# A change to a kernel

A Trainium2 kernel in raw Bass. Each change is traced through the code before it is run; then its result is given, and at the end why.

## The inputs

From the reference program:

~~~python
D_MODEL = 1024
BATCH = 1
SEQ = 512
DEPTH = 2
N_MIXERS = 2
N_ATTN_LAYERS = (DEPTH + 1) // 2
N_RWKV_LAYERS = DEPTH // 2
HEAD_DIM = 64
N_HEADS = D_MODEL // HEAD_DIM
N_META = 16
BLOCK = 128
D_FF = ((-(-8 * D_MODEL // 3)) + 255) // 256 * 256
DECAY_LORA = max(32, int(round(1.8 * D_MODEL ** 0.5 / 32)) * 32)
AAA_LORA = max(32, int(round(1.8 * D_MODEL ** 0.5 / 32)) * 32)
MV_LORA = max(32, int(round(1.3 * D_MODEL ** 0.5 / 32)) * 32)
GATE_LORA = max(32, int(round(0.6 * D_MODEL ** 0.8 / 32)) * 32)
RMS_EPS = 1e-6
GN_EPS = 64e-5
L2_EPS = 1e-12
kernel_name = 'hybrid_stickbreak_rwkv7_block'
_drawn_inputs = setup_inputs
def setup_inputs(seed: int = 0) -> dict:
    key = jax.random.key(seed)
    ks = jax.random.split(key, 32)
    D, H, N, F = D_MODEL, N_HEADS, HEAD_DIM, D_FF
    NA, NR = N_ATTN_LAYERS, N_RWKV_LAYERS
    def nrm(k, shape, scale):
        return jax.random.normal(k, shape, jnp.float32) * scale
    return {
        'x': nrm(ks[0], (BATCH, SEQ, D), 1.0),
        'meta_tokens': nrm(ks[1], (N_META, D), 1.0),
        'attn_norm': 1.0 + nrm(ks[2], (NA, D), 0.05),
        'w_qkv': nrm(ks[3], (NA, D, 3 * D), D ** -0.5),
        'w_o_attn': nrm(ks[4], (NA, D, D), D ** -0.5),
        'rwkv_norm': 1.0 + nrm(ks[5], (NR, D), 0.05),
        'rwkv_mu': jax.random.uniform(ks[6], (NR, 6, D), jnp.float32),
        'w_rkv': nrm(ks[7], (NR, 3, D, D), D ** -0.5),
        'w_o_rwkv': nrm(ks[8], (NR, D, D), D ** -0.5),
        'w0': jax.random.uniform(ks[9], (NR, D), jnp.float32, minval=-6.5, maxval=-1.5),
        'w1': nrm(ks[10], (NR, D, DECAY_LORA), D ** -0.5),
        'w2': nrm(ks[11], (NR, DECAY_LORA, D), DECAY_LORA ** -0.5),
        'a0': nrm(ks[12], (NR, D), 0.1),
        'a1': nrm(ks[13], (NR, D, AAA_LORA), D ** -0.5),
        'a2': nrm(ks[14], (NR, AAA_LORA, D), AAA_LORA ** -0.5),
        'v0': 1.0 + nrm(ks[15], (NR, D), 0.1),
        'v1': nrm(ks[16], (NR, D, MV_LORA), D ** -0.5),
        'v2': nrm(ks[17], (NR, MV_LORA, D), MV_LORA ** -0.5),
        'g1': nrm(ks[18], (NR, D, GATE_LORA), D ** -0.5),
        'g2': nrm(ks[19], (NR, GATE_LORA, D), GATE_LORA ** -0.5),
        'k_k': 0.85 + nrm(ks[20], (NR, D), 0.05),
        'k_a': 1.0 + nrm(ks[21], (NR, D), 0.05),
        'r_k': nrm(ks[22], (NR, H, N), 0.1),
        'ln_x_w': 1.0 + nrm(ks[23], (NR, D), 0.05),
        'ln_x_b': nrm(ks[24], (NR, D), 0.01),
        'ffn_norm': 1.0 + nrm(ks[25], (DEPTH, D), 0.05),
        'w_ffn_in': nrm(ks[26], (DEPTH, D, 2 * F), D ** -0.5),
        'w_ffn_out': nrm(ks[27], (DEPTH, F, D), F ** -0.5),
        'final_norm': 1.0 + nrm(ks[28], (D,), 0.05),
    }
def setup_inputs(seed=0):
    import zlib
    import numpy as np
    out = dict(_drawn_inputs(seed))
    spreads = {}
    factors = {'w1': 2.951,
     'w2': 2.902,
     'a0': 3.776,
     'v0': 72.452,
     'k_k': 2.712,
     'ln_x_w': 2.853,
     'ln_x_b': 8.0,
     'v1': 2.739,
     'v2': 2.753}
    for name, (base, spread) in spreads.items():
        noise = np.random.default_rng([zlib.crc32(name.encode()), seed]).standard_normal(out[name].shape)
        drawn = base * np.exp(spread * noise) if base else spread * noise
        out[name] = jnp.asarray(drawn.astype(out[name].dtype))
    for name, factor in factors.items():
        out[name] = (out[name] * factor).astype(out[name].dtype)
    return out
~~~

## The kernel

This version passes the check below. Parts that the changes do not touch are left out, as marked.

~~~python
import math
import concourse.bass as bass
from concourse import mybir
from concourse.alu_op_type import AluOpType as ALU
from contextlib import ExitStack
F32 = mybir.dt.float32
F32R = mybir.dt.float32r
ACT = mybir.ActivationFunctionType
ds = bass.ds
P = 128
D = 1024
T = 528
META = 16
SEQ = T - META
KT = D // P
HALF = T // 2
# ... lines 17 to 19 left out
H = 16
# ... lines 21 to 25 left out
C = 64
CHUNKS = -(-T // C)
TP = CHUNKS * C
# ... lines 29 to 48 left out
def setup(nc, d, ctx):
# ... lines 50 to 52 left out
    k.sb = lambda name, shape, dt=F32: ctx.enter_context(nc.sbuf_tensor(name, shape, dt))
# ... lines 54 to 57 left out
    k.heads, k.incl, k.strict, k.eye = (
        k.sb(n, [P, P if n == "heads" else C]) for n in ("heads", "incl", "strict", "eye"))
# ... lines 60 to 68 left out
    k.psg = ctx.enter_context(nc.psum_tensor("psg", [P, 4, 512], F32))
    k.psx = ctx.enter_context(nc.psum_tensor("psx", [P, 4, 512], F32))
# ... lines 71 to 84 left out
def vcol(k, name, which=0):
# ... lines 86 to 88 left out
    rows, _, cols = src.shape
# ... lines 90 to 112 left out
    k.t0, k.half = t0, (T - t0) // 2
# ... lines 114 to 123 left out
PAIRS = H // 2
# ... lines 125 to 129 left out
class Attention:
# ... lines 131 to 152 left out
        b.rows = area.tile("rows", [P, 2, P])
# ... lines 154 to 195 left out
    def scalar(self, act):
        k, d, b, nc = self.k, self.d, self.b, self.k.nc
        gain = vcol(k, 'attn_norm')
        for n, (name, which) in enumerate(VECTORS):
# ... lines 200 to 251 left out
        for p in range(PAIRS):
            last = p == PAIRS - 1
# ... lines 254 to 279 left out
    def vector(self, dve):
# ... lines 281 to 289 left out
        def evict(i, c):
            cols = slice(c * HALF, c * HALF + HALF)
            ps = self.banks(i)[c]
            if c == 0:
                dve.wait_ge(self.half_d.h, i + 1)
            else:
                dve.wait_ge(k.unit_done[i % 2].h, i // 2 + 1)
            freed = self.half_r if c == 0 else k.psum_free[i % 2]
            p, which = i // 3, i % 3
            if which == 0:
                nc.vector.scalar_tensor_tensor(b.q[:, cols], ps, HD ** -0.5, k.rstd[:, cols], ALU.mult,
                                               ALU.mult).then_inc(freed.h, 1)
            elif which == 1:
                nc.vector.tensor_tensor(b.kk[:, cols], ps, k.rstd[:, cols], ALU.mult).then_inc(freed.h, 1)
            else:
                if p and c == 0:
                    dve.wait_ge(self.v_saved.h, 16 * p)
                nc.vector.tensor_tensor(b.v[:, cols], ps, k.rstd[:, cols], ALU.mult).then_inc(freed.h, 1)
# ... lines 308 to 358 left out
        for p in range(PAIRS):
            last = p == PAIRS - 1
# ... lines 361 to 444 left out
    def tensor(self, pe, out):
        k, b, nc = self.k, self.b, self.k.nc
        mm = nc.tensor.matmul
# ... lines 448 to 464 left out
        def half(i, c, tiles=range(KT)):
# ... lines 466 to 472 left out
        def z(p):
# ... lines 474 to 486 left out
            for hp, ps in enumerate((k.psg, k.psx)):
                for bank, col, width, key, t0 in PIECES[:3]:
                    skip = t0 - key * P
                    size = min(width, P - skip)
# ... lines 491 to 517 left out
        def turn_v(p):
            self.wait_freed(pe, 3 * p + 2)
            pe.wait_ge(self.att_r.h, 4 * p + 2)
            for g in range(5):
                size = P if g < 4 else META
# ... lines 523 to 614 left out
    for half in range(2):
        w_in, w_out = d['w_ffn_in'][n], d['w_ffn_out'][n]
        out.append(Gemm(columns(w_in, (0, KT), lambda i, j, half=half: j * FT + half * FHALF + i), KT, FHALF,
                        fresh=fresh and half == 0))
# ... lines 619 to 635 left out
    for c, (at, size) in enumerate(spans):
# ... lines 637 to 644 left out
class Mlp:
    def __init__(self, k, n, wo, stages, nxt, first):
        self.k, self.n, self.nxt, self.tail, self.first = k, n, nxt, n == 1, first
        self.u0 = 2 * k.bodies
        self.spans = [(0, HALF), (HALF, HALF)] if n == 0 else [(META, SEQ)]
        self.t0 = self.spans[0][0]
        self.size = self.spans[0][1]
        self.gain = vcol(k, 'ffn_norm', n)
        self.srcs = [(wo.src(m // 2, m % 2), KT) for m in range(KT)]
        for half in range(2):
# ... lines 655 to 684 left out
    def wait_done(self, eng, i):
        u = self.u0 + i
        eng.wait_ge(self.k.unit_done[u % 2].h, u // 2 + 1)
# ... lines 688 to 690 left out
    def freed(self, i):
        return self.k.psum_free[(self.u0 + i) % 2].h
# ... lines 693 to 723 left out
        for half in range(2):
# ... lines 725 to 741 left out
    def vector(self, dve, b):
# ... lines 743 to 760 left out
        def low(m):
            dve.wait_ge(self.xh_r.h, m + 1)
            nc.vector.scalar_tensor_tensor(b.x_lo[:, m, self.t0:T], k.res[:, m, self.t0:T], self.gain(m),
                                           b.x_hi[:, m, self.t0:T].bitcast(F32), ALU.mult,
                                           ALU.subtract).then_inc(self.xl_r.h, 1)
        def residual(i, m):
            self.wait_done(dve, i)
            if self.n == 0 and i == 0:
                row = k.res[:, m, :]
                nc.vector.tensor_tensor(row[:, 0:HALF], row[:, 0:HALF], self.bank(i, 0), ALU.add)
                nc.vector.tensor_tensor(row[:, HALF:T], row[:, HALF:T], self.bank(i, 1), ALU.add).then_inc(self.freed(i), 1)
                return
            if self.n == 0 and i == 1:
                row = self.cols(k.res[:, m, :])
                nc.vector.tensor_tensor(row, row, k.psx[:, 0:2, 0:HALF], ALU.add).then_inc(self.freed(i), 1)
                return
            row = self.cols(k.res[:, m, :])
            nc.vector.tensor_tensor(row, row, self.psum(i % 2), ALU.add).then_inc(self.freed(i), 1)
        def residual_half(i, m, c):
            self.wait_done(dve, i)
            row = k.res[:, m, c * HALF:c * HALF + HALF]
            nc.vector.tensor_tensor(row, row, self.bank(i, c), ALU.add).then_inc(self.freed(i), 1)
# ... lines 783 to 813 left out
        for half in range(2):
            for r in range(FHALF):
# ... lines 816 to 819 left out
                nc.vector.tensor_tensor(self.cols(b.gate), self.psum(0), self.cols(k.rstd), ALU.mult)\
                    .then_inc(self.freed(g), 1)
# ... lines 822 to 828 left out
                nc.vector.tensor_tensor(self.cols(b.up), self.psum(1), self.cols(k.rstd), ALU.mult)\
                    .then_inc(self.freed(g + 1), 1)
# ... lines 831 to 836 left out
                if r == FHALF - 1:
                    dve.wait_ge(self.mh_r.h, c + 1)
                    nc.vector.tensor_tensor(b.mid_lo[:, r, self.t0:T], b.up[:, self.t0:T],
                                            b.mid_hi[:, r, self.t0:T].bitcast(F32), ALU.subtract).then_inc(self.ml_r.h, 1)
# ... lines 841 to 858 left out
    def tail_scalar(self, act, b):
        k, nc = self.k, self.k.nc
        nc.scalar.preload_act_table_set("natural_log_exp_and_others")
        for m in range(KT):
# ... lines 863 to 868 left out
            if m == 4:
                act.wait_ge(self.turned.h, 1)
                for g in range(GROUPS):
                    nc.scalar.activation(b.tok[:, g, 0:D // 2], k.psx[:, g, :], ACT.Copy).then_inc(self.copied.h, 1)
# ... lines 873 to 883 left out
        k, nc, first = self.k, self.k.nc, self.nxt
# ... lines 885 to 958 left out
    def gpsimd(self, pool, b):
# ... lines 960 to 965 left out
        for half in range(2):
            for r in range(FHALF - 1):
                c = half * FHALF + r
                pool.wait_ge(self.mh_r.h, c + 1)
                nc.gpsimd.tensor_tensor(b.mid_lo[:, r, self.t0:T], b.up[:, self.t0:T],
                                        b.mid_hi[:, r, self.t0:T].bitcast(F32), ALU.subtract).then_inc(self.ml_r.h, 1)
    def tensor(self, pe, b):
# ... lines 973 to 978 left out
        def products(i, rows, x_hi, x_lo, count, spans=None):
# ... lines 980 to 986 left out
        for half in range(2):
# ... lines 988 to 1008 left out
            for m in range(2 * KT if halved else KT):
                i = self.out_unit(half, m)
                u = begin(i)
                spans = [m // KT] if halved else range(len(self.spans))
# ... lines 1013 to 1034 left out
        k, (at, size) = self.k, self.spans[c]
# ... lines 1036 to 1042 left out
        k, first = self.k, self.first
# ... lines 1044 to 1083 left out
    mids, rows = Area(k.nc, r.base + 4 * arr, r.put_base), Area(k.nc, r.base + 2 * arr, r.base + 3 * arr)
# ... lines 1085 to 1090 left out
    def at(name, shape, offset, dt=F32):
# ... lines 1092 to 1121 left out
    for n, (first, second, rank) in LORA.items():
# ... lines 1123 to 1128 left out
    for n, which in (('r', 0), ('k', 1), ('v_big', 2)):
# ... lines 1130 to 1136 left out
class Area:
    def __init__(self, nc, at, end):
        self.nc, self.at, self.end = nc, at, end
    def tile(self, name, shape, dt=F32):
        size = 4
        for n in shape[1:]:
            size *= n
        at = -(-self.at // 32) * 32
        assert at + size <= self.end, name
        self.at = at + size
# ... lines 1147 to 1151 left out
R_UNITS = (23, 25, 26, 27, 28, 29, 30, 31)
FRONT_UNITS = 32
MIX_V, MIX_W, MIX_K, MIX_G, MIX_A, MIX_R = (KT * n for n in range(6))
class Front:
    def __init__(self, k, d, r, mus, lora, u0):
        self.k, self.d, self.r, self.u0 = k, d, r, u0
# ... lines 1158 to 1161 left out
        for first, second, name in ((V1, V2, 'v'), (W1, W2, 'w'), (A1, A2, 'a')):
# ... lines 1163 to 1179 left out
    def dest(self, n):
# ... lines 1181 to 1184 left out
        return r.b_hi[:, m, :], low[:, m, PAD:TP]
    def wait_done(self, eng, i):
        u = self.u0 + i
        eng.wait_ge(self.k.unit_done[u % 2].h, u // 2 + 1)
    def wait_freed(self, eng, i):
        u = self.u0 + i
# ... lines 1191 to 1196 stand in the diff
        eng.wait_ge((self.odd_r if m % 2 else self.even_r).h, c * KT // 2 + m // 2 + 1)
    def cols(self, c, skip=0):
        return slice(c * HALF + skip, c * HALF + HALF + skip)
    def normalize_half(self, dve, m, c):
# ... lines 1201 to 1203 left out
        k.nc.vector.scalar_tensor_tensor(r.xn[:, m, self.cols(c, 1)], k.res[:, m, self.cols(c)], vcol(k, 'rwkv_norm')(m),
                                         k.rstd[:, self.cols(c)], ALU.mult, ALU.mult).then_inc(self.xn_r.h, 1)
    def part_half(self, act, m, c):
# ... lines 1207 to 1209 left out
        self.k.nc.scalar.activation(self.r.tmp[m][:, self.cols(c)], self.r.xn[:, m, self.cols(c, 1)], ACT.Copy,
                                    scale=self.r.omu[:, self.omu[0], m:m + 1]).then_inc(self.part_r.h, 1)
    def mix_half(self, dve, m, c):
        if m == 0 and c == 0:
            dve.wait_ge(self.pads_r.h, 1)
# ... lines 1215 to 1222 left out
    def low_half(self, dve, m, c):
        hi, lo = self.dest(m)
        dve.wait_ge(self.hi_r.h, KT * c + m + 1)
        self.k.nc.vector.tensor_tensor(lo[:, self.cols(c)], self.r.tmp[m][:, self.cols(c)], hi[:, self.cols(c)].bitcast(F32),
                                       ALU.subtract).then_inc((self.odd_r if m % 2 else self.even_r).h, 1)
# ... lines 1228 to 1241 left out
    def high(self, act, n):
        if n == MIX_W:
            act.wait_ge(self.spilled.h, 16)
        if n in (MIX_K, MIX_G, MIX_A, MIX_R):
            self.wait_done(act, {MIX_K: V_UNITS[-1], MIX_G: W1, MIX_A: G1 + 1, MIX_R: K_UNITS[-1]}[n])
        act.wait_ge(self.mix_r.h, KT + n + 1)
        self.k.nc.scalar.activation(self.dest(n)[0], self.r.tmp[n % AHEAD][:], ACT.Copy).then_inc(self.hi_r.h, 1)
# ... lines 1249 to 1253 left out
    def sync(self, sp):
# ... lines 1255 to 1257 left out
        for i in range(2, FRONT_UNITS):
            unit_load(k, sp, self.u0 + i, self.srcs[i], KT)
            if i == 3:
                sp.dma_start(r.kk_in[:, :, PAD:TP], k.v_first).then_inc(self.vf_in.h, 16)
    def scalar(self, act):
        k, r, nc = self.k, self.r, self.k.nc
        def second(which, out, bias):
            for m in range(KT):
# ... lines 1266 to 1269 left out
                nc.scalar.activation(real(out, m), k.psx[:, 2 * (m % 2):2 * (m % 2) + 2, 0:HALF], ACT.Sigmoid,
                                     bias=bias(m)).then_inc(self.turn_r.h, 1)
        def evict(out, units, m):
            self.wait_done(act, units[m])
            nc.scalar.activation(real(out, m), halves(k, (self.u0 + units[m]) % 2), ACT.Copy)\
                .then_inc(self.freed(units[m]), 1)
        def hidden(i, rank, index):
# ... lines 1277 to 1282 stand in the diff
                                 halves(k, (self.u0 + G1 + j) % 2)[0:G_HALF], ACT.Sigmoid).then_inc(self.freed(G1 + j), 1)
        def k_evict(m):
            act.wait_ge(self.v_step.h, 2 * m + 1)
            evict(r.kk_in, K_UNITS, m)
        def square(m):
# ... lines 1288 to 1290 left out
            nc.scalar.activation(r.sq[m % 2][:].rearrange("p (a b) -> p a b", a=2), real(r.kk_in, m), ACT.Square,
                                 scale=vcol(k, 'k_k')(m)).then_inc(self.sq_r.h, 1)
        def key_scale(m):
# ... lines 1294 to 1296 left out
            nc.scalar.activation(r.ka[m % 2], r.aa[:, m, PAD:TP], ACT.Identity, scale=vcol(k, 'k_a')(m),
                                 bias=r.omka[:, m:m + 1]).then_inc(self.ka_r.h, 1)
        def parts(first, last):
            for n in range(first, last + 1):
# ... lines 1301 to 1333 left out
        nc.scalar.activation(r.hid[:].rearrange("p (a b) -> p a b", a=2), halves(k, (self.u0 + W1) % 2)[0:C],
                             ACT.Tanh).then_inc(self.freed(W1), 1)
        self.weights_hi(act, 12)
        self.wait_freed(act, W1)
        nc.scalar.activation(r.hid_hi[:], r.hid[:], ACT.Copy).then_inc(self.hid_h.h, 1)
# ... lines 1339 to 1378 left out
        highs(44, 47)
        square(7)
# ... lines 1381 to 1387 stand in the diff
        nc.scalar.activation(r.n16[:], r.n16[:], ACT.Sqrt).then_inc(self.root_r.h, 1)
        key_scale(0)
        key_scale(1)
        self.weights_hi(act, 27)
# ... lines 1392 to 1408 stand in the diff
        nc.scalar.preload_act_table_set("natural_log_exp_and_others")
# ... lines 1410 to 1418 stand in the diff
            for n in ns:
                self.mix(dve, n)
# ... lines 1421 to 1424 left out
        def v_evict(m):
            i = V_UNITS[m]
            j, out = (self.u0 + i) % 2, real(r.vv, m)
            self.wait_done(dve, i)
            dve.wait_ge(self.turn_r.h, m + 1)
            nc.vector.tensor_tensor(out, real(r.kk_in, m), halves(k, j), ALU.subtract).then_inc(self.v_step.h, 1)
            dve.wait_ge(self.v_step.h, 2 * m + 1)
            nc.vector.tensor_tensor(out, out, real(r.rr, m), ALU.mult).then_inc(self.v_step.h, 1)
            dve.wait_ge(self.v_step.h, 2 * m + 2)
            nc.vector.tensor_tensor(out, out, halves(k, j), ALU.add).then_inc(self.freed(i), 1)
        def hidden_low(i, rank, index):
            dve.wait_ge(self.hid_h.h, index + 1)
            nc.vector.tensor_tensor(r.hid_lo[0:rank, :].rearrange("p (a b) -> p a b", a=2),
                                    halves(k, (self.u0 + i) % 2)[0:rank],
                                    r.hid_hi[0:rank, :].bitcast(F32).rearrange("p (a b) -> p a b", a=2),
                                    ALU.subtract).then_inc(self.freed(i), 1)
# ... lines 1441 to 1497 left out
        nc.vector.tensor_tensor(r.hid_lo[:], r.hid[:], r.hid_hi[:].bitcast(F32), ALU.subtract).then_inc(self.hid_l.h, 1)
# ... lines 1499 to 1503 left out
        mixed(28, 29)
        self.weights_lo(dve, 16)
# ... lines 1506 to 1512 stand in the diff
        mixed(32, 33, 34, 35)
        self.weights_lo(dve, 19)
# ... lines 1515 to 1528 left out
        nc.vector.tensor_scalar(r.n16[:].rearrange("p (a b) -> p a b", a=2), k.psx[0:H, 0:2, 0:HALF], 1e-24, None,
# ... lines 1530 to 1541 left out
        nc.vector.tensor_tensor(r.ghid_lo, r.ghid[:], r.ghid_hi[:].bitcast(F32), ALU.subtract)
# ... lines 1543 to 1550 left out
        self.weights_lo(dve, 31)
        key_unit(6)
        key_unit(7)
# ... lines 1554 to 1560 stand in the diff
        k, r, nc = self.k, self.r, self.k.nc
        n = VECTORS.index(('k_a', 0))
        at = VECTORS.index(('mu', 0))
# ... lines 1564 to 1585 left out
        nc.gpsimd.memset(r.xn[:, :, 0:1], 0.0).then_inc(self.pads_r.h, 1)
        pool.wait_ge(self.rs_r.h, 2)
# ... lines 1588 to 1594 stand in the diff
        for m in range(KT):
            pool.wait_ge(self.kk_r.h, 2 * m + 1)
            pool.wait_ge(self.ka_r.h, m + 1)
            done = nc.gpsimd.tensor_tensor(r.aa[:, m, PAD:TP], r.aa[:, m, PAD:TP], r.xn[:, m, PAD:TP], ALU.mult)
# ... lines 1599 to 1602 left out
        pool.wait_ge(self.kk_r.h, 2 * KT)
        nc.gpsimd.tensor_tensor(r.ch.bk[:, :, 0, :], r.aa[:, :, 0:C], r.ch.w_inv[:], ALU.mult)
# ... lines 1605 to 1611 stand in the diff
            pe.wait_ge(k.psum_free[u % 2].h, u // 2 + 1)
            return u % 2
# ... lines 1614 to 1635 stand in the diff
            j = u % 2
            pe.wait_ge(k.lo_ready[j].h, u // 2 + 1)
            pe.sem_inc(k.psum_free[j].h, 1)
            for m in range(KT):
# ... lines 1640 to 1642 left out
                for half in range(2):
                    cols = slice(half * HALF, half * HALF + HALF)
                    for a, (w, x) in enumerate(((k.w_hi, r.hid_hi), (k.w_hi, r.hid_lo), (k.w_lo, r.hid_hi))):
                        done = nc.tensor.matmul(k.psx[:, 2 * (m % 2) + half, 0:HALF], w[j][0:rank, m, :], x[0:rank, cols],
# ... lines 1647 to 1732 left out
        rows = slice(C * hp, C * hp + C)
# ... lines 1734 to 1750 left out
HC = C // 2
# ... lines 1752 to 1755 left out
def chunk_stage(k, r, g2, wo):
    nc = k.nc
    with ExitStack() as tmp:
# ... lines 1759 to 1761 left out
        ch = r.ch
        ch.state = sb("state", [P, KT, C])
        ar, bkt = [ch.ar0, sb("ar1", [P, KT, 2, C])], [sb(f"bkt{q}", [P, KT, 2, C]) for q in range(2)]
        uv, arm = ([sb(f"{n}{q}", [P, H, C]) for q in range(2)] for n in ("uv", "arm"))
        xt, av = ([sb(f"{n}{q}", [P, KT, C]) for q in range(2)] for n in ("xt", "av"))
        w_end = [sb(f"w_end{q}", [P, KT, 1]) for q in range(2)]
        bk, akm = ch.bk, sb("akm", [P, H, C])
        low, xs, wt = (sb(n, [P, KT, C]) for n in ("low", "xs", "wt"))
# ... lines 1770 to 1783 left out
        a_ps, l_ps, wy_ps, s_ps = bank[1], bank[3], bank[3], bank[6]
        dt_ps, dx_ps, t_ps = (k.psg[:, n, 0:KT * HC].rearrange("p (m c) -> p m c", c=HC) for n in range(3))
        first_s_ps, first_t_ps = (k.psx[:, n, 0:KT * HC].rearrange("p (m c) -> p m c", c=HC) for n in (2, 3))
        pair_ps, u_ps = k.psx[:, 0:2, :], k.psx[:, 2:4, :]
# ... lines 1788 to 1806 left out
        def chunk(t, c):
            return t[:, :, ds(c * C, C)]
# ... lines 1809 to 1814 left out
        u0 = 2 * k.bodies
        with nc.Block() as block:
# ... lines 1817 to 1827 left out
            def _(act):
                def decays(n):
                    nc.scalar.activation(ch.w_ext[:, :, 1:C + 1], chunk(r.gs, n), ACT.Exp, scale=DECAY)
                    nc.scalar.activation(ch.w_inv[:], chunk(r.gs, n), ACT.Exp, scale=-DECAY).then_inc(exps.h, 1)
                def copy_v(n):
                    nc.scalar.activation(vc[:, :, 1, :], chunk(r.vv, n), ACT.Copy).then_inc(vc_r.h, 1)
                def eyes(p):
                    nc.scalar.activation(block_cols_of_pairs(xt[p][:], 1, 0).rearrange("p m g w -> p m (g w)"),
                                         over_pairs(ch.eye[:].rearrange("p (g two) -> p g two", two=2)[:, :, 0]), ACT.Copy)
                    nc.scalar.activation(block_cols_of_pairs(xs[:], 1, 1).rearrange("p m g w -> p m (g w)"),
                                         over_pairs(ch.eye[:].rearrange("p (g two) -> p g two", two=2)[:, :, 1]),
                                         ACT.Copy).then_inc(eye_r.h, 1)
                def step(c, q, chain, prep, ahead):
                    n, p = c + 1, 1 - q
                    if prep:
                        act.wait_ge(lps.h, n + 1)
                        nc.scalar.activation(low[:], l_ps, ACT.Copy).then_inc(low_r.h, 1)
                        act.wait_ge(tb_d.h, n + 1)
                        nc.scalar.activation(bkt[p][:].rearrange("p m a c -> p (m a) c"),
                                             pair_ps.rearrange("p b (m c) -> p (b m) c", c=C),
                                             ACT.Copy).then_inc(bkt_r.h, 1)
                        act.wait_ge(tv_d.h, n + 1)
                        nc.scalar.activation(uv[p][C:P, :, :].rearrange("p (two m) c -> p m two c", two=2),
                                             pair_ps[C:P].rearrange("p b (m two c) -> p (b m) two c", two=2, c=C), ACT.Copy)\
                            .then_inc(uvv_r.h, 1)
                    if chain:
                        act.wait_ge(u_d.h, c + 1)
                        nc.scalar.activation(uv[q][0:C, :, :], u_ps[0:C].rearrange("p b (m c) -> p (b m) c", c=C),
                                             ACT.Copy).then_inc(u_r.h, 1)
                    if prep:
                        if c > 0:
                            act.wait_ge(state_r.h, c)
                        nc.scalar.activation(w_end[p][:], r.gs[:, :, ds(n * C + C - 1, 1)], ACT.Exp,
# ... lines 1861 to 1864 left out
                        if c == -1:
                            act.wait_ge(g_in.h, 2 * 16)
                            nc.scalar.activation(r.g_hi[:], r.g_raw[:], ACT.Copy).then_inc(g_hi.h, 1)
                    if chain and not prep:
                        act.wait_ge(dx_d.h, level_count(c, levels - 1))
# ... lines 1870 to 1877 stand in the diff
                            nc.scalar.activation(chunk(r.gs, c), gate_ps.rearrange("p (m c) -> p m c", c=C), ACT.Copy)\
                                .then_inc(gate_r.h, 1)
                        if levels_of(n) == levels:
                            act.wait_ge(t_d.h, level_count(n, levels - 1))
                            nc.scalar.activation(quarter[:], t_ps, ACT.Copy).then_inc(quarter_r.h, 1)
                        act.wait_ge(av_d.h, n + 1)
                        nc.scalar.activation(av[p][:], a_ps, ACT.Copy).then_inc(av_r.h, 1)
# ... lines 1885 to 1891 left out
            def _(pool):
                def products(n):
# ... lines 1894 to 1896 left out
                    nc.gpsimd.tensor_tensor(bk[:, :, 0, :], chunk(r.aa, n), ch.w_inv[:], ALU.mult)
                    nc.gpsimd.tensor_tensor(bk[:, :, 1, :], chunk(r.kk_in, n), ch.w_inv[:], ALU.mult).then_inc(bk_r.h, 1)
                def step(c, q, chain, prep, ahead):
# ... lines 1900 to 1909 left out
            def _(dve):
                def products(n, p):
                    dve.wait_ge(exps.h, n + 1)
                    if n == 0:
                        nc.vector.memset(ch.state[:], 0.0).then_inc(ones_r.h, 1)
# ... lines 1915 to 1922 stand in the diff
                    dve.wait_ge(lps.h, n + 1)
                    odd = block_cols_of_pairs(xt[p][:], 1, 1).rearrange("p m g w -> p m (g w)")
# ... lines 1925 to 1940 left out
                def next_xt(n, p, e):
                    dve.wait_ge(dx_d.h, level_count(n, e))
                    if e == levels - 1:
                        for rows in (slice(0, HC), slice(C, C + HC)):
                            part = xt[p][rows, :, HC:C]
                            last = nc.vector.tensor_tensor(part, part, dt_ps[rows, :, :], ALU.subtract)
                        last.then_inc(xt_r.h, 1)
                    else:
                        w = 2 ** (e + 1)
                        part = block_cols_of_pairs(xt[p][:], w, 1)
                        nc.vector.tensor_tensor(part, part, dt_ps.rearrange("p m (g w) -> p m g w", w=w),
                                                ALU.subtract).then_inc(xt_r.h, 1)
                def next_xs(n, e):
                    w = 2 ** (e + 1)
                    if e == levels - 2:
                        nc.vector.tensor_tensor(xs[:, :, 0:w], xs[:, :, 0:w], dx_ps[:, :, 0:w], ALU.subtract)\
                            .then_inc(xs_r.h, 1)
                    elif e < levels_of(n) - 1:
                        part = block_cols_of_pairs(xs[:], w, 0)
                        nc.vector.tensor_tensor(part, part, dx_ps.rearrange("p m (g w) -> p m g w", w=w),
                                                ALU.subtract).then_inc(xs_r.h, 1)
                quad_ps = pair_ps.rearrange("p b (m c) -> p b m c", c=2 * C)
                def masks(mask):
                    rows, _ = mask.shape
                    return mask.rearrange("p (o a c) -> p o a c", o=1, a=1).broadcast_to([rows, 2, KT // 2, C])
                def pairs(half):
# ... lines 1967 to 1975 stand in the diff
                    n, p = c + 1, 1 - q
                    if c == 0:
                        dve.wait_ge(g_hi.h, 1)
                        nc.vector.tensor_tensor(r.g_lo[:], r.g_raw[:], r.g_hi[:].bitcast(F32), ALU.subtract).then_inc(g_lo.h, 1)
                    if prep:
                        first_xt(n, p)
                        first_xs(n)
# ... lines 1983 to 1991 stand in the diff
                    if prep:
                        next_xt(n, p, 0)
# ... lines 1994 to 2011 left out
                    if chain and prep:
# ... lines 2013 to 2026 left out
            def _(pe):
                mm = nc.tensor.matmul
                def settle():
# ... lines 2030 to 2039 stand in the diff
                    for m in range(KT):
                        for h, _, rows in heads[2 * m:2 * m + 2]:
                            mm(first_t_ps[rows, m, :], bk[rows, m, 0, :], block_cols(ar[p][rows, m, 0, :], 1, 1)
                               .rearrange("p g w -> p (g w)"), start=True, stop=True)
                        for h, _, rows in heads[2 * m:2 * m + 2]:
                            mm(first_s_ps[across(rows), m, :], ar[p][rows, m, 0, :], block_cols(bk[rows, m, 0, :], 1, 0)
                               .rearrange("p g w -> p (g w)"), start=True, stop=True)
                        for h, _, rows in heads[2 * m:2 * m + 2]:
                            last = mm(l_ps[rows, m, :], ar[p][rows, m, 0, :], bk[rows, m, 0, :], start=True, stop=True)
                    last.then_inc(lps.h, 1)
                def turn_bk(n):
                    if n:
                        pe.wait_ge(arm_r.h, 2 * n)
                    for m in range(KT):
                        last = nc.tensor.transpose(pair_ps[:, m // 4, (m % 4) * P:(m % 4) * P + P],
                                                   bk[:, m, :, :].rearrange("p a c -> p (a c)"), k.ident[:])
                    last.then_inc(tb_d.h, 1)
                def turn_v(n):
# ... lines 2058 to 2060 left out
                    for m in range(KT):
                        last = nc.tensor.transpose(pair_ps[:, m // 4, (m % 4) * P:(m % 4) * P + P],
                                                   vc[:, m, :, :].rearrange("p a c -> p (a c)"), k.ident[:])
# ... lines 2064 to 2079 stand in the diff
                    pe.wait_ge(arm_r.h, 2 * n + 2)
                    pe.wait_ge(xs_r.h, xs_count(n, levels_of(n) - 1))
                    settle()
                    for h, m, rows in heads:
                        last = mm(a_ps[rows, m, :], akm[C:P, at(h), :], uv[p][C:P, at(h), :], start=True, stop=True)
                    last.then_inc(av_d.h, 1)
                def times_x(n, p, e, beside=None):
# ... lines 2087 to 2092 left out
                    for m in range(KT):
# ... lines 2094 to 2096 left out
                        for h, _, rows in heads[2 * m:2 * m + 2]:
                            to = across(rows)
                            if e == levels - 1:
                                last = mm(t_ps[to.start:to.start + HC, m, :], low[rows, m, 0:HC], xt[p][rows, m, HC:C],
                                          start=True, stop=True)
                            else:
                                last = mm(t_ps[to, m, :].rearrange("p (g w) -> p g w", w=w), low[rows, m, :],
                                          block_cols(xt[p][rows, m, :], w, 1), start=True, stop=True)
                    last.then_inc(t_d.h, 1)
                def x_times(n, e):
# ... lines 2107 to 2113 left out
                    for m in range(KT):
                        for h, _, rows in heads[2 * m:2 * m + 2]:
                            at_x = across(rows)
                            if e == levels - 1:
                                low_rows, at_x = slice(rows.start, rows.start + HC), slice(at_x.start, at_x.start + HC)
                                last = mm(dt_ps[low_rows, m, :], xs[at_x, m, 0:HC], quarter[at_x, m, :], start=True, stop=True)
                            else:
                                last = mm(dt_ps[rows, m, :].rearrange("p (g w) -> p g w", w=w), xs[at_x, m, :],
                                          block_cols(turned[e][at_x, m, :], w, 1), start=True, stop=True)
                        if e < levels_of(n) - 1:
                            for h, _, rows in heads[2 * m:2 * m + 2]:
                                at_x = across(rows)
                                if e == levels - 2:
                                    last = mm(dx_ps[at_x, m, 0:w], turned[e][at_x, m, :], xs[at_x, m, 0:w],
                                              start=True, stop=True)
                                else:
                                    last = mm(dx_ps[at_x, m, :].rearrange("p (g w) -> p g w", w=w), turned[e][at_x, m, :],
                                              block_cols(xs[at_x, m, :], w, 0), start=True, stop=True)
                    last.then_inc(dx_d.h, 1)
                def begin_w(c, prep):
# ... lines 2134 to 2140 stand in the diff
                    if m == KT - 1 and rows.start:
                        done.then_inc(w_d.h, 1)
                def chain_u(c, q):
                    pe.wait_ge(wt_r.h, c + 1)
                    settle()
                    for h, m, rows in heads:
                        last = mm(u_ps[0:C, h % 2, m * C:m * C + C], xt[q][rows, m, :], wt[rows, m, :], start=True,
                                  stop=True)
                    last.then_inc(u_d.h, 1)
                def y_state_product(c, q, m, rows):
                    mm(wy_ps[rows, m, :], ch.state[rows, m, :], ar[q][rows, m, 1, :], start=m == 0, stop=True,
                       skip_group_check=True)
                def chain_y(c, q):
                    pe.wait_ge(u_r.h, c + 1)
                    for h, m, rows in heads:
                        last = mm(wy_ps[rows, m, :], uv[q][:, at(h), :], arm[q][:, at(h), :], start=False, stop=True,
                                  skip_group_check=True)
                    last.then_inc(y_d.h, 1)
                def chain_s(c, q):
                    for h, m, rows in heads:
                        last = mm(s_ps[rows, m, :], bkt[q][:].rearrange("p m a c -> p m (a c)")[:, m, rows],
                                  uv[q][:, at(h), :], start=True, stop=True)
                    last.then_inc(s_d.h, 1)
                def gate(m, j):
                    if m == 0 and j == 0:
                        pe.wait_ge(g_lo.h, 1)
                    for a, (w, x) in enumerate(((r.g_hi, r.ghid_hi), (r.g_hi, r.ghid_lo), (r.g_lo, r.ghid_hi))):
                        done = mm(gate_ps, w[:, j, m, :], x[:, j, META:T], start=j == 0 and a == 0, stop=j == 1 and a == 2,
                                  skip_group_check=True)
                    if j == 1:
# ... lines 2171 to 2182 stand in the diff
                        turn_v(n)
                        x_times(n, 0)
# ... lines 2185 to 2187 left out
                    if chain:
# ... lines 2189 to 2191 left out
                    if prep:
                        times_x(n, p, 1, y_state)
                        quads(n, p, 0, (0,))
                        x_times(n, 1)
                        quads(n, p, 0, (1,))
                        times_x(n, p, 2)
# ... lines 2198 to 2204 stand in the diff
                        if levels_of(n) == levels:
                            quads(n, p, 1, (0,))
# ... lines 2207 to 2211 left out
                    if chain and prep:
# ... lines 2213 to 2222 left out
def rwkv_arrays(k):
# ... lines 2224 to 2227 left out
    r.ch = State()
    r.ch.mk = k.sem("chunk_masks")
    r.ch.incl, r.ch.strict, r.ch.eye, r.ch.first_t, r.ch.first_s, r.ch.cross = (
        k.incl, k.strict, k.eye, k.first_t, k.first_s, k.cross)
    area = Area(k.nc, k.high_base, SBUF_END)
    r.base = area.at = -(-area.at // 32) * 32
    r.gs, r.aa, r.rr, r.xn, r.vv, r.kk_in = (area.tile(n, [P, KT, TP]) for n in ("gs", "aa", "rr", "xn", "vv", "kk_in"))
    r.free = area.at
    first = Area(k.nc, r.free, SBUF_END)
    r.ch.exps = k.sem("c_exps")
    r.ch.w_ext, r.ch.w_inv = first.tile("w_ext", [P, KT, C + 1]), first.tile("w_inv", [P, KT, C])
    r.ch.bk, r.ch.ar0 = first.tile("bk", [P, KT, 2, C]), first.tile("ar0", [P, KT, 2, C])
# ... lines 2240 to 2260 left out
    rows = k.res[:].rearrange("p a b -> p (a b)")
# ... lines 2262 to 2266 left out
class Output:
# ... lines 2268 to 2282 left out
    def scalar(self, act):
        k, nc = self.k, self.k.nc
        def high(m):
            act.wait_ge(self.fin_r.h, m + 1)
            nc.scalar.activation(k.x_hi[:, m, META:T], self.fin[m % 2], ACT.Copy).then_inc(self.xh_r.h, 1)
        for m in range(KT):
# ... lines 2289 to 2292 left out
            if m >= 2:
                act.wait_ge(self.y_r.h, 2 * (m - 2) + 1)
# ... lines 2295 to 2300 left out
    def vector(self, dve):
# ... lines 2302 to 2308 left out
        def finish(m):
            q = m % 2
            dve.wait_ge(self.rs_r.h, 2 * m + 2)
            nc.vector.scalar_tensor_tensor(self.u[q], self.center[q], lnw(m), self.rs[q], ALU.mult, ALU.mult)\
                .then_inc(self.y_r.h, 1)
            dve.wait_ge(self.y_r.h, 2 * m + 1)
            nc.vector.scalar_tensor_tensor(self.u[q], self.u[q], lnb(m), self.bon[q], ALU.add, ALU.add)\
                .then_inc(self.y_r.h, 1)
            dve.wait_ge(self.y_r.h, 2 * m + 2)
# ... lines 2318 to 2326 left out
        for m in range(KT):
            q = m % 2
            dve.wait_ge(self.sums_d.h, m + 1)
            nc.vector.tensor_tensor(self.bon[q], self.bonus[q], r.vv[:, m, self.late], ALU.mult).then_inc(self.bon_r.h, 1)
# ... lines 2331 to 2345 left out
    def tensor(self, pe, out):
        k, r, nc = self.k, self.r, self.k.nc
        mm = nc.tensor.matmul
        def head_sums(m):
            q = m % 2
            if m >= 2:
                pe.wait_ge(self.y_r.h, 2 * (m - 2) + 1)
# ... lines 2353 to 2355 left out
            mm(self.bonus[q], r.heads[:], self.prod[q], start=True, stop=True).then_inc(self.sums_d.h, 1)
        def variance(m):
# ... lines 2358 to 2361 left out
            mm(self.var[q], r.heads[:], self.sq[q], start=True, stop=True).then_inc(self.var_d.h, 1)
# ... lines 2363 to 2392 left out
~~~

## The check

Each version is built for the chip and then run in the instruction-level simulator with its race detector on. The run must end, and the outputs must be finite and agree with the reference within bounds. A version can fail by a data race, a semaphore race, a deadlock, NaN or inf, wrong values, a read of memory that it has not written, or a refusal by the build. The simulator fills memory that was never written with NaN and refuses most reads of bytes that still belong to an earlier tile. The race detector takes semaphore waits and drains, with what follows from them, as order. Queue order serves between TensorE's matmuls and transposes, except in the row-tile case below; on another engine it does not order a compute instruction's write after an earlier compute instruction's read, whatever the distance. It also counts as data races, when nothing orders them, two engines on one PSUM bank and 32-partition quadrant, reads included; two matmuls from different row tiles of one tiling mode into one bank and quadrant; and two Pool instructions in which different Q7 cores both read or both write the same 16 partitions, the cores being counted from each operand's start partition. A wait on an engine's compute instruction covers its earlier compute instructions. Most reads of SBUF or PSUM bytes last written under another tensor's name are refused, padding included.

## Change 1, to the kernel above

~~~diff
--- before.py
+++ after.py
@@ -1191,6 +1191,8 @@
         eng.wait_ge(self.k.psum_free[u % 2].h, u // 2 + 2)
     def freed(self, i):
         return self.k.psum_free[(self.u0 + i) % 2].h
+    def spans(self, n):
+        return [(META, SEQ)] if n >= MIX_R else [(0, HALF), (HALF, HALF)]
     def wait_low(self, eng, n):
         eng.wait_ge((self.odd_r if n % 2 else self.even_r).h, KT // 2 + n // 2 + 1)
     def wait_low_half(self, eng, m, c):
@@ -1277,6 +1279,11 @@
             self.wait_done(act, i)
             nc.scalar.activation(r.hid_hi[0:rank, :].rearrange("p (a b) -> p a b", a=2), halves(k, (self.u0 + i) % 2)[0:rank],
                                  ACT.Copy).then_inc(self.hid_h.h, 1)
+        def r_evict(m):
+            i = R_UNITS[m]
+            self.wait_done(act, i)
+            nc.scalar.activation(r.rr[:, m, C:TP], k.psg[:, 2 * ((self.u0 + i) % 2), :], ACT.Copy)\
+                .then_inc(self.freed(i), 1)
         def gate_hidden(j):
             self.wait_done(act, G1 + j)
             nc.scalar.activation(r.ghid[:, j, :].rearrange("p (a b) -> p a b", a=2),
@@ -1381,7 +1388,7 @@
         hidden(A1, LORA['a'][2], 2)
         self.weights_hi(act, 24)
         self.weights_hi(act, 25)
-        evict(r.rr, R_UNITS, 0)
+        r_evict(0)
         second(2, r.aa, vcol(k, 'a0'))
         self.weights_hi(act, 26)
         act.wait_ge(self.clip_r.h, 1)
@@ -1392,17 +1399,17 @@
         self.wait_done(act, A2)
         self.wait_freed(act, G1 + 1)
         nc.scalar.activation(r.ghid_hi[:], r.ghid[:], ACT.Copy).then_inc(self.gh_hi.h, 1)
-        evict(r.rr, R_UNITS, 1)
+        r_evict(1)
         self.weights_hi(act, 28)
-        evict(r.rr, R_UNITS, 2)
+        r_evict(2)
         key_scale(2)
         key_scale(3)
         self.weights_hi(act, 29)
-        evict(r.rr, R_UNITS, 3)
+        r_evict(3)
         key_scale(4)
         key_scale(5)
         self.weights_hi(act, 30)
-        evict(r.rr, R_UNITS, 4)
+        r_evict(4)
         key_scale(6)
         key_scale(7)
         self.weights_hi(act, 31)
@@ -1410,9 +1417,9 @@
         act.wait_ge(self.norm_r.h, 2)
         nc.scalar.activation(r.ch.w_ext[:, :, 1:C + 1], r.gs[:, :, 0:C], ACT.Exp, scale=DECAY)
         nc.scalar.activation(r.ch.w_inv[:], r.gs[:, :, 0:C], ACT.Exp, scale=-DECAY).then_inc(r.ch.exps.h, 1)
-        evict(r.rr, R_UNITS, 5)
-        evict(r.rr, R_UNITS, 6)
-        evict(r.rr, R_UNITS, 7)
+        r_evict(5)
+        r_evict(6)
+        r_evict(7)
     def vector(self, dve):
         k, r, nc = self.k, self.r, self.k.nc
         def mixed(*ns):
@@ -1506,7 +1513,7 @@
         mixed(30, 31)
         lowered(28, 30)
         self.weights_lo(dve, 17)
-        dve.wait_ge(self.pads_r.h, 6)
+        dve.wait_ge(self.pads_r.h, 5)
         running(0)
         running(1)
         self.weights_lo(dve, 18)
@@ -1554,7 +1561,7 @@
         nc.vector.memset(r.ch.w_ext[:, :, 0:1], 1.0).then_inc(self.v_step.h, 1)
         dve.wait_ge(self.v_step.h, 2 * KT + 1)
         dve.wait_ge(r.ch.exps.h, 1)
-        dve.wait_ge(self.pads_r.h, 7)
+        dve.wait_ge(self.pads_r.h, 6)
         dve.wait_ge(self.kk_r.h, 2 * KT)
         nc.vector.tensor_tensor(r.ch.ar0[:, :, 0, :], r.xn[:, :, 0:C], r.ch.w_ext[:, :, 0:C], ALU.mult)
     def gpsimd(self, pool):
@@ -1588,7 +1595,7 @@
         nc.gpsimd.memset(r.reset[:], 1.0).then_inc(k.pads.h, 1)
         pool.wait_ge(k.pads.h, 9)
         nc.gpsimd.memset(r.reset[:].rearrange("p (c t) -> p c t", t=C)[:, :, 0:1], 0.0)
-        for t in (r.gs, r.aa, r.rr, r.vv, r.kk_in):
+        for t in (r.gs, r.aa, r.vv, r.kk_in):
             nc.gpsimd.memset(t[:, :, 0:PAD], 0.0).then_inc(self.pads_r.h, 1)
         pool.wait_ge(self.mix_r.h, 7 * KT)
         nc.gpsimd.memset(r.xn[:, :, 0:PAD], 0.0).then_inc(self.pads_r.h, 1)
@@ -1605,7 +1612,6 @@
         nc.gpsimd.tensor_tensor(r.ch.bk[:, :, 1, :], r.kk_in[:, :, 0:C], r.ch.w_inv[:], ALU.mult)
     def tensor(self, pe, second_sums):
         k, r, nc = self.k, self.r, self.k.nc
-        spans = [(0, HALF), (HALF, HALF)]
         def begin(i):
             u = self.u0 + i
             pe.wait_ge(k.lo_ready[u % 2].h, u // 2 + 1)
@@ -1614,22 +1620,22 @@
         def row_products(i, n, c):
             j, t = (self.u0 + i) % 2, n % KT
             hi, lo = self.dest(n)
-            at, size = spans[c]
+            at, size = self.spans(n)[c]
             for a, (w, x) in enumerate(((k.w_hi[j], hi), (k.w_hi[j], lo), (k.w_lo[j], hi))):
                 done = nc.tensor.matmul(k.psg[:, 2 * j + c, 0:size], w[:, t, :], x[:, at:at + size],
                                         start=t == 0 and a == 0, stop=t == KT - 1 and a == 2)
-            if t == KT - 1 and c == 1:
+            if t == KT - 1 and c == len(self.spans(n)) - 1:
                 done.then_inc(k.unit_done[j].h, 1)
         def unit(i, first):
             begin(i)
-            for c in range(2):
+            for c in range(len(self.spans(first))):
                 for t in range(KT):
                     row_products(i, first + t, c)
         def unit_by_rows(i, first):
             begin(i)
             for t in range(KT):
                 self.wait_low(pe, first + t)
-                for c in range(2):
+                for c in range(len(self.spans(first))):
                     row_products(i, first + t, c)
         def second(i, rank, which):
             u = self.u0 + i
@@ -1870,8 +1876,9 @@
                         for j in range(2):
                             unit_hi(k, act, u0 + j, KT)
                     if chain:
-                        act.wait_ge(y_d.h, c + 1)
-                        nc.scalar.activation(chunk(r.xn, c), wy_ps, ACT.Copy).then_inc(y_r.h, 1)
+                        if c:
+                            act.wait_ge(y_d.h, c)
+                            nc.scalar.activation(chunk(r.xn, c), wy_ps, ACT.Copy).then_inc(y_r.h, 1)
                     if prep:
                         if chain:
                             act.wait_ge(gate_d.h, c + 1)
@@ -1915,8 +1922,8 @@
                         dve.wait_ge(ones_r.h, 1)
                     else:
                         nc.vector.tensor_tensor(ar[p][:, :, 0, :], chunk(r.xn, n), ch.w_ext[:, :, 0:C], ALU.mult)
-                    nc.vector.tensor_tensor(ar[p][:, :, 1, :], chunk(r.rr, n), ch.w_ext[:, :, 1:C + 1],
-                                            ALU.mult).then_inc(ar_r.h, 1)
+                        nc.vector.tensor_tensor(ar[p][:, :, 1, :], chunk(r.rr, n), ch.w_ext[:, :, 1:C + 1],
+                                                ALU.mult).then_inc(ar_r.h, 1)
                 def eye_cols(odd):
                     return over_pairs(ch.eye[:].rearrange("p (g two) -> p g two", two=2)[:, :, odd])
                 def first_xt(n, p):
@@ -1967,9 +1974,13 @@
                     return slice(half * KT // 2, (half + 1) * KT // 2)
                 def keys(n, half):
                     dve.wait_ge(quad.h, 2 * n + half + 1)
-                    nc.vector.tensor_tensor(akm[C:P, :, :].rearrange("p (b m) c -> p b m c", b=2)[:, :, pairs(half), :],
-                                            quad_ps[C:P, :, :, 0:C], masks(ch.strict[C:P, :]), ALU.mult)
+                    done = nc.vector.tensor_tensor(akm[C:P, :, :].rearrange("p (b m) c -> p b m c", b=2)[:, :, pairs(half), :],
+                                                   quad_ps[C:P, :, :, 0:C], masks(ch.strict[C:P, :]), ALU.mult)
+                    if n == 0:
+                        done.then_inc(arm_r.h, 1)
                 def reads(n, p, half):
+                    if n == 0:
+                        return
                     nc.vector.tensor_tensor(arm[p][:].rearrange("p (b m) c -> p b m c", b=2)[:, :, pairs(half), :],
                                             quad_ps[:, :, :, C:2 * C], masks(ch.incl[:]), ALU.mult).then_inc(arm_r.h, 1)
                 def step(c, q, chain, prep, ahead):
@@ -1983,9 +1994,12 @@
                         next_t(n, 0)
                     if chain:
                         dve.wait_ge(av_r.h, c + 1)
-                        dve.wait_ge(w_d.h, c + 1)
-                        nc.vector.scalar_tensor_tensor(wt[:], wy_ps, -1.0, av[q][:], ALU.mult, ALU.subtract)\
-                            .then_inc(wt_r.h, 1)
+                        if c:
+                            dve.wait_ge(w_d.h, c)
+                            nc.vector.scalar_tensor_tensor(wt[:], wy_ps, -1.0, av[q][:], ALU.mult, ALU.subtract)\
+                                .then_inc(wt_r.h, 1)
+                        else:
+                            nc.vector.tensor_scalar(wt[:], av[q][:], -1.0, None, ALU.mult).then_inc(wt_r.h, 1)
                         if not prep:
                             for j in range(2):
                                 unit_lo(k, dve, u0 + j, KT)
@@ -2030,10 +2044,11 @@
                     pe.sem_inc(settled.h, 1)
                 def l_products(n, p):
                     if n:
-                        pe.wait_ge(ar_r.h, n + 1)
+                        pe.wait_ge(ar_r.h, n)
                         pe.wait_ge(bk_r.h, n)
                     if n > 1:
-                        pe.wait_ge(y_r.h, n - 1)
+                        if n > 2:
+                            pe.wait_ge(y_r.h, n - 2)
                         pe.wait_ge(s_step.h, n - 1)
                         pe.wait_ge(gate_r.h, n - 1)
                     settle()
@@ -2064,16 +2079,15 @@
                     last.then_inc(tv_d.h, 1)
                 def quads(n, p, half, parts=(0, 1)):
                     if half == 0 and parts[0] == 0:
-                        if n == 0:
-                            pe.wait_ge(ar_r.h, 1)
                         pe.wait_ge(uvv_r.h, n + 1)
                     elif half == 1 and parts[0] == 0:
                         pe.wait_ge(arm_r.h, 2 * n + 1)
                     first = half * KT + parts[0] * KT // 2
+                    size = P if n else C
                     for h, m, rows in heads[first:first + len(parts) * KT // 2]:
-                        last = mm(pair_ps[:, h % 2, (m % 4) * P:(m % 4) * P + P],
+                        last = mm(pair_ps[:, h % 2, (m % 4) * P:(m % 4) * P + size],
                                   bk[rows, m, :, :].rearrange("p a c -> p (a c)"),
-                                  ar[p][rows, m, :, :].rearrange("p a c -> p (a c)"), start=True, stop=True)
+                                  ar[p][rows, m, :, :].rearrange("p a c -> p (a c)")[:, 0:size], start=True, stop=True)
                     if parts[-1] == 1:
                         last.then_inc(quad.h, 1)
                 def a_v(n, p):
@@ -2134,7 +2148,7 @@
                     if c:
                         pe.wait_ge(state_r.h, c)
                         if not prep:
-                            pe.wait_ge(y_r.h, c)
+                            pe.wait_ge(y_r.h, c - 1)
                         settle()
                 def w_product(c, q, m, rows):
                     done = mm(wy_ps[rows, m, :], ar[q][rows, m, 0, :], ch.state[rows, m, :], start=True, stop=True)
@@ -2171,12 +2185,12 @@
                         done.then_inc(gate_d.h, 1)
                 def step(c, q, chain, prep, ahead):
                     n, p = c + 1, 1 - q
-                    w = (lambda m, rows: w_product(c, q, m, rows)) if chain else None
-                    y_state = (lambda m, rows: y_state_product(c, q, m, rows)) if chain else None
+                    w = (lambda m, rows: w_product(c, q, m, rows)) if c > 0 else None
+                    y_state = (lambda m, rows: y_state_product(c, q, m, rows)) if c > 0 else None
                     if prep:
                         l_products(n, p)
                         turn_bk(n)
-                    if chain:
+                    if c > 0:
                         begin_w(c, prep)
                     if prep:
                         times_x(n, p, 0, w)
@@ -2198,7 +2212,7 @@
                     else:
                         for h, m, rows in heads:
                             y_state(m, rows)
-                    if chain:
+                    if c > 0:
                         chain_y(c, q)
                     if prep:
                         x_times(n, 2)
~~~

### Trace

1. The hunks in order.
 - `spans(n)`: gives one span (16, 512) for n >= 40 and two halves otherwise.
 - `r_evict(m)`: ACT copies 512 columns of one psg bank into `r.rr[:, m, C:TP]`. It replaces eight `evict` calls.
 - `pads_r`: the memset of `rr` padding goes, and the waits 6 and 7 become 5 and 6.
 - `row_products`, `unit`, `unit_by_rows`: use the new spans.
 - ACT chunk step: the y copy only for c > 0, with `y_d` >= c.
 - DVE `products`: the second half of `ar` and the `ar_r` increment only for n > 0.
 - `keys`/`reads`: at n = 0 `keys` increments `arm_r` and `reads` returns.
 - `wt`: at c = 0 a `tensor_scalar` of `av`, with no `w_d` wait.
 - PE: new counts for `ar_r` and `y_r`, narrower `quads(0)`; `begin_w`, w, `y_state` and `chain_y` are skipped at c = 0.

2. Shapes of the r units. T = 528, C = 64, CHUNKS = 9, TP = 576; the real columns fill PAD:TP, so PAD = 48 and token 16 sits at column 64 = C. `r.rr[:, m, 64:576]` is 512 columns and `k.psg[:, 2*j, :]` is 512 fp32, one full 2 KiB bank. The operand `x[:, 16:528]` fits the 528-wide views. `unit_done` fires at t = 7, c = 0, since `len(spans) - 1` is 0. One `freed` per unit remains. This agrees.

3. Does anyone still read `rr` columns 0:64? The printed chunk reader is `chunk(r.rr, n)`, now only for n >= 1, columns 64 up. `v_evict` reads `real(r.rr, m)`, the earlier gate contents, before the r units overwrite them. The Output product of `rr` is left out; its printed neighbour uses `self.late`. No printed line reads the unwritten padding.

4. `pads_r`: one memset of `xn[:, :, 0:1]` gives 1, four more give 5, the `xn` padding gives 6. The waits 5 and 6 match those totals exactly.

5. `ar_r`: after products(n) it is n, and `l_products(n)` waits n. At n = 0, `quads` takes `[:, 0:64]` of (a c), which is a = 0, the half that the front wrote and that `l_products(0)` already reads. It writes 64 columns per pair; `keys` reads `quad_ps[C:P, ..., 0:C]`, exactly those. `reads(0)` would have read the others and returns. `arm_r` still reaches 1 and 2 at n = 0, then 3 and 4 at n = 1, so waits 2n+1 and 2n+2 hold.

6. `y_d`, `y_r`, `w_d`: each is incremented first at c = 1, so after chunk c each is c. ACT waits `y_d` >= c, DVE `w_d` >= c. `begin_w(8)` waits `y_r` >= 7, the copies of chunks 1 to 7. `l_products(n)` waits n-2: at n = 3 that is 1, chunk 1's copy; at n = 2 no y copy exists. Bank 3 is protected.

7. `wt` at c = 0: the old value was -wy - av with wy = 0, so -av is the same. Both tiles are SBUF fp32, and `av_r` >= 1 orders the read. `wt_r` is still incremented once.

8. What waits went with the skipped `chain_y(0)`? Its first line is `pe.wait_ge(u_r.h, c + 1)`. `u_r` is ACT's signal that `uv[q][0:C]` has been copied out of `u_ps`, that is `k.psx[:, 2:4, :]`, psx banks 2 and 3. `chain_s` follows with no wait of its own: it reads `uv[q][:, at(h), :]` and writes `s_ps = bank[6]`. Does something else put PE after `u_r` >= 1?

9. PE in step c = 0, n = 1: `l_products(1)`, `turn_bk`, `times_x(0)`, `turn_v`, `x_times(0)`, `chain_u(0)` (waits `wt_r` >= 1, increments `u_d`), then `times_x(1)`, `quads` halves, `x_times(1)`, `times_x(2)`, `x_times(2)`, `quads(.., 1, (0,))` and later levels, some left out. The printed waits are `uvv_r` >= 2 (ACT's copy just before the u copy, hence no cover) and `arm_r` >= 3 (DVE, which at c = 0 waits `quad`, `dx_d`, `av_r` >= 1 from the previous step). None follows from the u copy. `low_r` also lies before it on ACT.

10. Could `quarter_r` close it? ACT copies `quarter` after the u copy, so PE's last `x_times` would be covered by waiting for it. But ACT's program puts `act.wait_ge(gate_d.h, c + 1)` and the gate copy before the quarter copy. So PE must issue gate(0) before that last level can be waited on; otherwise the two engines would block. Gate is therefore issued with no cover from `quarter_r`.

11. Which bank does gate use? Its definition is left out. `l_products` writes psg bank 3, psx 2 and psx 3, and waits `y_r`, `s_step` and `gate_r`; the first two match wy (bank 3) and s (bank 6), which leaves psx 3 for gate, a bank of `u_ps`. The inference is strong but not printed. On that reading gate's matmuls write psx bank 3, partitions 0-63 included, while ACT may still read `u_ps` there. The Trainium skill's PSUM page says that a TensorE write beside a ScalarE access in one bank and quadrant collides.

12. `chain_s(0)`: its call site is left out, in the lines around `if chain and prep:`. If it comes before the last `x_times`, it reads `uv[q][0:64]` unordered with ACT's write and writes psx 2, the other `u_ps` bank. At c >= 1 `chain_y` still waits, so only chunk 0 is exposed. `a_v` reads the other slot p, rows C:P, covered by `uvv_r`.

13. Weighing: the counts of steps 2 to 7 agree. The one lost order is PE after `u_r` at c = 0. It has two victims, `u_ps` banks under gate and `chain_s`, and `uv` under `chain_s`. The detector needs an ordering chain, and the printed lines give none. A left-out wait could still close it, but a data race is the forecast, met in chunk 0.

Verdict before the run: it fails with a data race (chance of passing: 17 in 100).

### Result

The version failed with a data race.

~~~text
RaceCondition: Single-core race (core 0)
READ(uv0_10759) without proper synchronization with prior op WRITE(uv0_10759) which is Activation instruction #607, but this READ is only synchronized with Activation instructions through #606.
Prior Instruction I-10817 : ACT Activation wait:S[c_u_done]>=1 out=[dt.float32@uv0_10759_set:[[1024, 64], [1, 1024]]] in=[dt.float32@psx_set+1024:[[2048, 64], [1, 1024]], 0, 1, 0] func=ActivationFunctionType.Copy  update:S[c_u]++1
Current Instruction I-12034 :  PE Matmult out=[dt.float32@psx_set+1024:[[2048, 64], [1, 64]]] in=[dt.float32@uv0_10759_set:[[1024, 128], [1, 64]], dt.float32@bkt0_10757_set:[[1024, 128], [1, 64]]] start_tensor_calc=True stop_tensor_calc=True tile_size=(128, 64) tile_position=(0, 0) 
~~~

## Trying a fix

Steps 8 and 12 found it: `chain_s(0)` reads `uv0` with PE covered through Activation #606, while the `uv0` copy is #607, ending `c_u` at 1. Skipping `chain_y(0)` dropped that wait. Restoring it at that call's place also covers step 11's likely gate bank.

~~~diff
--- before.py
+++ after.py
@@ -2215,4 +2215,6 @@
                     if c > 0:
                         chain_y(c, q)
+                    elif chain:
+                        pe.wait_ge(u_r.h, c + 1)
                     if prep:
                         x_times(n, 2)
~~~

At c = 0 PE again waits `u_r` >= 1 where `chain_y(0)` used to wait, so `uv0`, the earlier `bkt0` copy and both `u_ps` banks are covered. The place is unchanged from the passing kernel and `u_d` is already sent, so no deadlock comes from it. The risk left is a second fault of the change in left-out lines, such as an old count on `y_r`, `w_d` or `ar_r`; the printed counts agree, so a pass is likely. Chance of passing: 82 in 100.

The patched version passed the check.

The run confirms that a wait on `u_r` at `chain_y(0)`'s old place is enough for the check; the patched version was not run on a chip. It cures the fault: PE takes this wait at chunk 0 only, and the rest of the change stays. Whether gate needed the cover was tested by no run and rests on left-out lines. A wait between that place and `chain_s`'s first read would also order the read.

## Why change 1 failed

The deciding rule comes from the check: only semaphore waits, drains and what follows from them give order across engines. Before change 1, `chain_y` ran at chunk 0 too, and its first line, the wait on `u_r`, protected the later `chain_s`, which has none of its own.

A chip is exposed too: the overview page of the Trainium skill says that engines synchronize only through semaphores, so the matmul could read what `uv0` held before the copy.

The trace in hindsight. The forecast was right. Step 8 decided it, asking which wait left with `chain_y(0)`; step 9 showed that the wait on `uvv_r` covers only "ACT's copy just before the u copy", which fits the failure. Steps 11 and 12 rested on left-out lines: gate's bank and where `chain_s` is called. The message bears out the unordered `uv` read of step 12 and that `s_ps` lies in `u_ps`. The gate collision of step 11 stays unconfirmed: no message names it, and the patched version's wait stands ahead of `x_times(n, 2)`, so its pass cannot tell. The covering wait that step 13 allowed for is absent on this path.

To carry over. When a change skips a whole helper on one trip, list the waits inside it and check each later instruction on that engine which relied on them, here `chain_s` relying on `chain_y`'s `u_r` wait.
